# A change to a kernel

A Trainium2 kernel in Tile for eight cores. Each change is traced through the code before it is run; then its result is given, and at the end why.

## The inputs

From the reference program:

~~~python
D_MODEL = 1024
BATCH = 1
SEQ = 256
DEPTH = 1
CHUNK = 64
N_META = 16
Q_BLOCK = 128
ROPE_THETA = 10000.0
NORM_EPS = 1e-6
NEG_INF = -1e30
FOX_HEADS = 8
FOX_HEAD_DIM = 64
DSA_HEADS = 8
Q_RANK = 256
KV_RANK = 128
QK_NOPE_DIM = 64
QK_ROPE_DIM = 32
V_HEAD_DIM = 64
IDX_HEADS = 4
IDX_HEAD_DIM = 64
IDX_ROPE_DIM = 32
IDX_TOPK_MAX = 256
N_EXPERTS = 32
TOP_K = 4
D_EXPERT = D_MODEL
SWIGLU_ALPHA = 1.702
SWIGLU_LIMIT = 7.0
EXPERT_BLOCK = 128
FOX_WIDTH = FOX_HEADS * FOX_HEAD_DIM
DSA_WIDTH = DSA_HEADS * V_HEAD_DIM
IN_SPLITS = (FOX_WIDTH, FOX_WIDTH, FOX_WIDTH, FOX_HEADS, Q_RANK, KV_RANK, QK_ROPE_DIM, IDX_HEAD_DIM, IDX_HEADS, D_MODEL, D_MODEL)
D_IN = sum(IN_SPLITS)
kernel_name = 'hybrid_fox_dsa_moe_meta_layer'
_drawn_inputs = setup_float32
def setup_float32(seed: int = 0) -> dict:
    key = jax.random.key(0)
    ks = jax.random.split(key, 24)
    f32 = jnp.float32
    L = DEPTH
    def nrm(k, shape, scale):
        return jax.random.normal(k, shape, f32) * scale
    def gain(k, shape):
        return 1.0 + 0.02 * jax.random.normal(k, shape, f32)
    return {
        'x': nrm(ks[0], (BATCH, SEQ, D_MODEL), 1.0),
        'meta_tokens': nrm(ks[1], (N_META, D_MODEL), 1.0),
        'norm_mix_g': gain(ks[2], (L, D_MODEL)),
        'w_in': nrm(ks[3], (L, D_MODEL, D_IN), D_MODEL ** -0.5),
        'b_forget': nrm(ks[4], (L, FOX_HEADS), 0.1),
        'q_norm_g': gain(ks[5], (L, Q_RANK)),
        'w_uq': nrm(ks[6], (L, Q_RANK, DSA_HEADS * (QK_NOPE_DIM + QK_ROPE_DIM)), Q_RANK ** -0.5),
        'kv_norm_g': gain(ks[7], (L, KV_RANK)),
        'w_uk': nrm(ks[8], (L, DSA_HEADS, QK_NOPE_DIM, KV_RANK), KV_RANK ** -0.5),
        'w_uv': nrm(ks[9], (L, DSA_HEADS, KV_RANK, V_HEAD_DIM), KV_RANK ** -0.5),
        'w_qidx': nrm(ks[10], (L, Q_RANK, IDX_HEADS * IDX_HEAD_DIM), Q_RANK ** -0.5),
        'kidx_ln_g': gain(ks[11], (L, IDX_HEAD_DIM)),
        'kidx_ln_b': nrm(ks[12], (L, IDX_HEAD_DIM), 0.02),
        'w_branch_a': nrm(ks[13], (L, FOX_WIDTH, D_MODEL), FOX_WIDTH ** -0.5),
        'w_branch_b': nrm(ks[14], (L, DSA_WIDTH, D_MODEL), DSA_WIDTH ** -0.5),
        'w_out': nrm(ks[15], (L, D_MODEL, D_MODEL), D_MODEL ** -0.5),
        'norm_ffn_g': gain(ks[16], (L, D_MODEL)),
        'w_router': nrm(ks[17], (L, D_MODEL, N_EXPERTS), D_MODEL ** -0.5),
        'b_router': nrm(ks[18], (L, N_EXPERTS), 0.01),
        'w_gate_up': nrm(ks[19], (L, N_EXPERTS, D_MODEL, 2 * D_EXPERT), D_MODEL ** -0.5),
        'b_gate_up': nrm(ks[20], (L, N_EXPERTS, 2 * D_EXPERT), 0.01),
        'w_down': nrm(ks[21], (L, N_EXPERTS, D_EXPERT, D_MODEL), D_EXPERT ** -0.5),
        'b_down': nrm(ks[22], (L, N_EXPERTS, D_MODEL), 0.01),
        'norm_final_g': gain(ks[23], (D_MODEL,)),
    }
def setup_float32(seed=0):
    import zlib
    import numpy as np
    out = dict(_drawn_inputs(seed))
    spreads = {}
    factors = {'kv_norm_g': 3.241, 'b_gate_up': 8.0, 'b_down': 8.0, 'norm_final_g': 2.904}
    for name, (base, spread) in spreads.items():
        noise = np.random.default_rng([zlib.crc32(name.encode()), seed]).standard_normal(out[name].shape)
        drawn = base * np.exp(spread * noise) if base else spread * noise
        out[name] = jnp.asarray(drawn.astype(out[name].dtype))
    for name, factor in factors.items():
        out[name] = (out[name] * factor).astype(out[name].dtype)
    return out
def setup_inputs():
    return {k: jnp.asarray(v).astype(jnp.bfloat16) for k, v in setup_float32(0).items()}
~~~

## The kernel

This version passes the check below. Parts that the changes do not touch are left out, as marked.

~~~python
import numpy as np
import ml_dtypes
import concourse.bass as bass
from concourse import mybir
F32 = mybir.dt.float32
F16 = mybir.dt.float16
BF16 = mybir.dt.bfloat16
ALU = mybir.AluOpType
ACT = mybir.ActivationFunctionType
AX = mybir.AxisListType
GROUPS = [list(range(8))]
EPS = 1e-6
NEG = -1e30
CAP = 64
def input_shard_spec():
    ax = ("core_a", "core_b", "hbm")
    return {
        "w_gate_up": (None, ax, None, None),
        "b_gate_up": (None, ax, None),
        "w_down": (None, ax, None, None),
        "w_branch_a": (None, None, ax),
        "w_branch_b": (None, None, ax),
        "w_out": (None, ax, None),
    }
def _tables():
# ... lines 26 to 40 left out
    adm_own = np.tile(np.where(adm[own], 0.0, NEG).astype(np.float32), (1, 4, 1))
    return rope_all, qtab, adm_own
def kernel(tc, ins, outs):
    nc = tc.nc
    V, S, G, PE, SY = nc.vector, nc.scalar, nc.gpsimd, nc.tensor, nc.sync
# ... lines 46 to 56 left out
    c_f32 = nc.inline_tensor(np.concatenate([i128, o128, rmat, np.tile(np.arange(64, dtype=np.float32), (128, 1)),
# ... lines 58 to 63 left out
    for e in range(4):
        for q in range(4):
            e16[4 * e + q, e // 2, q, e % 2] = 1.0
    c_e16 = nc.inline_tensor(e16.reshape(16, -1).astype(bf), name="c_e16")
    x, meta, w_in = ins["x"][0], ins["meta_tokens"], ins["w_in"][0]
    with tc.tile_pool(name="big", bufs=1) as big, tc.psum_pool(name="ps", bufs=8) as pp:
        size = {F32: 4, F16: 2, BF16: 2}
        class Mem:
            def __init__(self, total):
                self.small, self.gaps, self.live, self.pre = 0, [(4096, total)], {}, {}
            def tile(self, shape, dt, name, top=False):
                if name in self.pre:
                    return self.pre.pop(name)
                n = size[dt]
                for d in shape[1:]:
                    n *= d
                n = (n + 31) // 32 * 32
                if n <= 64 and not top:
                    self.small += n
                    assert self.small <= 4096
                    return big.tile(shape, dt, name=name, offset=self.small - n)
                fits = [g for g in self.gaps if g[1] - g[0] >= n]
                assert fits, (name, n, self.gaps, sorted((v, k) for k, v in self.live.items()))
                g = max(fits) if top else min(fits)
                self.gaps.remove(g)
                off = g[1] - n if top else g[0]
                rest = (g[0], off) if top else (off + n, g[1])
                if rest[1] > rest[0]:
                    self.gaps.append(rest)
                assert name not in self.live, name
                self.live[name] = (off, off + n)
                return big.tile(shape, dt, name=name, offset=off)
            def free(self, names):
                for nm in names.split():
                    if nm not in self.live:
                        continue
                    self.gaps.append(self.live.pop(nm))
                self.gaps.sort()
                out = []
                for g in self.gaps:
                    if out and out[-1][1] == g[0]:
                        out[-1] = (out[-1][0], g[1])
                    else:
                        out.append(g)
                self.gaps = out
        mem = Mem(212800)
        pre = {n: mem.tile(sh, dt, n) for n, sh, dt in (
# ... lines 111 to 114 left out
        pre.update({n: mem.tile(sh, dt, n, top=True) for n, sh, dt in (
            ("gu0", [128, 4, 8, 512], BF16), ("gu1", [128, 4, 8, 512], BF16), ("dn0", [128, 8, 1024], BF16),
            ("dn1", [128, 8, 1024], BF16), ("oall", [64, 8, 256], F16), ("oball", [128, 2, 512], F16), ("rcm", [128, 2, 1024], F16))})
        mem.pre = pre
        def ps(shape, dt=F32):
            return pp.tile(shape, dt, name="ps", tag="ps")
        def load(name, shape, dt, src, eng=None):
            t = mem.tile(shape, dt, name=name)
            (eng or SY).dma_start(out=t[:], in_=src)
            return t
        x01 = mem.tile([128, 2, 1024], BF16, name="x01")
        xom = mem.tile([64, 1024], BF16, name="xom")
        cb = load("cb", [128, 256], BF16, c_b16[:, :], S)
        idb, cneg = cb[:, 0:128], cb[:, 128:256]
        for j in range(2):
            SY.dma_start(out=xom[32 + 16 * j:48 + 16 * j, :], in_=x[bass.ds(pid * 16 + 128 * j, 16), :])
            S.dma_start(out=xom[16 * j:16 * j + 16, :], in_=meta[:, :])
        for j in range(2):
            SY.dma_start(out=x01[:, j, :], in_=x[128 * j:128 * j + 128, :])
        gain = mem.tile([18, 128], BF16, name="gain")
        for r, nm in ((0, "norm_mix_g"), (8, "norm_ffn_g"), (16, "q_norm_g")):
# ... lines 136 to 142 left out
        ch = load("ch", [128, 576], F16, c_f16[:, :])
        idh, trih, trii, onesh = ch[:, 0:128], ch[:, 128:256], ch[:, 256:384], ch[:, 384:512]
        selt = ch[:, 512:576].rearrange("p (j c) -> p j c", j=2)
        klg = load("klg", [128, 64], BF16, ins["kidx_ln_g"][0:1, :].to_broadcast([128, 64]), G)
# ... lines 147 to 153 left out
        w_f = mem.tile([128, 8, 193], BF16, name="w_f")
        for i in range(3):
            SY.dma_start(out=w_f[:, :, 64 * i:64 * i + 64], in_=wv[:, :, bass.ds(pid * 64 + 512 * i, 64)])
        SY.dma_start(out=w_f[:, :, 192:193], in_=wv[:, :, bass.ds(pid + 1536, 1)])
        w_uk = load("w_uk", [64, 8, 128], BF16, ins["w_uk"][0].rearrange("h n r -> n h r"))
        w_g = mem.tile([128, 8, 256], BF16, name="w_g")
        SY.dma_start(out=w_g[:, :, 0:128], in_=wv[:, :, bass.ds(pid * 128 + 2028, 128)])
        SY.dma_start(out=w_g[:, :, 128:256], in_=wv[:, :, bass.ds(pid * 128 + 3052, 128)])
        w_uv = load("w_uv", [128, 8, 64], BF16, ins["w_uv"][0].rearrange("h r v -> r h v"))
        wa = load("wa", [64, 8, 128], BF16, ins["w_branch_a"][0].rearrange("(h n) d -> n h d", h=8))
# ... lines 164 to 166 left out
        brt = load("brt", [32, 32], BF16, ins["b_router"][0:1, :].to_broadcast([32, 32]))
        gu_t, dn_t = [], {}
        wgu = ins["w_gate_up"][0]
        wdn = ins["w_down"][0]
        flow = []
        def chunk(out, in_):
            d = SY.dma_start(out=out, in_=in_).ins
            if len(flow) >= 4:
                tc.add_manual_dep(d, flow[-4].name, mybir.DependencyInfo(mybir.DependencyClass.Sync, mybir.DependencyReason.DATA),
                                  reason="bounded weight prefetch")
            flow.append(d)
        def load_gu(e):
            t = mem.tile([128, 4, 8, 512], BF16, name="gu%d" % e, top=True)
            v = wgu[e].rearrange("(k p) (h q f) -> p q k h f", p=128, h=2, q=4)
            for q in range(4):
                for k in (0, 4):
                    for h in range(2):
                        chunk(t[:, q, k:k + 4, 256 * h:256 * h + 256], v[:, q, k:k + 4, h, :])
            gu_t.append(t)
        def load_dn(e):
            t = mem.tile([128, 8, 1024], BF16, name="dn%d" % e, top=True)
            v = wdn[e].rearrange("(k p) f -> p k f", p=128)
            for k in range(8):
                chunk(t[:, k, :], v[:, k, :])
                dn_t[e, k] = t[:, k, :]
        def load_dn23(t):
            v = t[:].rearrange("p q k f -> p (q k f)").rearrange("p (k i d) -> p k i d", k=8, i=2)
            for k in range(8):
                for i in range(2):
                    chunk(v[:, k, i, :], wdn[2 + i].rearrange("(k p) f -> p k f", p=128)[:, k, :])
                    dn_t[2 + i, k] = v[:, k, i, :]
        load_gu(0)
        load_gu(1)
        gfin = mem.tile([128, 256], BF16, name="gfin")
        for g in range(4):
            SY.dma_start(out=gfin[32 * g:32 * g + 32, :], in_=ins["norm_final_g"][256 * g:256 * g + 256].unsqueeze(0).to_broadcast([32, 256]))
        bdn = load("bdn", [32, 1024], BF16, ins["b_down"][0])
        bgu = mem.tile([16, 2, 256], BF16, name="bgu")
        for e in range(4):
            SY.dma_start(out=bgu[4 * e:4 * e + 4], in_=ins["b_gate_up"][0][e].rearrange("(h q f) -> q h f", h=2, q=4))
        e16t = load("e16t", [16, 2, 4, 128], BF16, c_e16[:, :].rearrange("p (a b c) -> p a b c", a=2, b=4))
        load_dn(0)
        load_dn(1)
        pw = mem.tile([128, 8], F32, name="pw")
        V.memset(pw[:], -0.5)
        def rsqrt(out, in_, parts, n):
            G.tensor_tensor(out=out, in0=in_, in1=pw[:parts, :n], op=ALU.pow)
        with tc.manual_schedule(engines={mybir.EngineType.PE}):
            with tc.high_priority():
                pgn = ps([128, 18], BF16)
                PE.transpose(out=pgn[:], in_=gain[:], identity=idb[:18, :18])
                gmf = mem.tile([128, 8], F32, name="gmf")
                V.tensor_copy(out=gmf[:], in_=pgn[:, 0:8])
                gffn = mem.tile([128, 8], BF16, name="gffn")
                V.tensor_copy(out=gffn[:], in_=pgn[:, 8:16])
                qng = mem.tile([128, 2], BF16, name="qng")
                V.tensor_copy(out=qng[:], in_=pgn[:, 16:18])
                xoh = mem.tile([128, 8, 32], F16, name="xoh")
                xol = mem.tile([128, 8, 32], F16, name="xol")
                xoT = mem.tile([128, 8, 32], F32, name="xoT")
                xof = mem.tile([128, 8, 32], F32, name="xof")
                xT = mem.tile([128, 8, 272], BF16, name="xT")
# ... lines 229 to 233 left out
                V.tensor_tensor(out=xol[:], in0=xof[:], in1=xoh[:], op=ALU.subtract)
                S.copy(out=xT[:, :, 0:16], in_=pt[:, :, 0:16])
                for j in range(2):
                    p = ps([128, 8, 128], BF16)
                    for k in range(8):
                        PE.transpose(out=p[:, k, :], in_=x01[:, j, 128 * k:128 * k + 128], identity=idb)
                    if j:
                        V.tensor_copy(out=xT[:, :, 144:272], in_=p[:])
                    else:
                        S.copy(out=xT[:, :, 16:144], in_=p[:])
                last_x = S.copy(out=xoT[:], in_=pt[:, :, 32:64])
            sq = mem.tile([128, 1024], BF16, name="sq")
            ssx = mem.tile([128, 3], F32, name="ssx")
            V.memset(ssx[:], 1024.0)
            with tc.issue_after(last_x.ins):
                for j in range(2):
                    S.activation(out=sq[:], in_=x01[:, j, :], func=ACT.Square, accum_out=ssx[:, j:j + 1])
                S.activation(out=sq[:64], in_=xom[:], func=ACT.Square, accum_out=ssx[:64, 2:3])
            vx = mem.tile([128, 3], F32, name="vx")
            rx = mem.tile([128, 3], F32, name="rx")
            ex_ = mem.tile([128, 3], F32, name="ex_")
            eo = mem.tile([128, 1], F32, name="eo")
            V.memset(eo[:], 0.0)
            def x_scales():
                G.tensor_scalar(out=vx[:], in0=ssx[:], scalar1=1.0 / 1024, scalar2=EPS, op0=ALU.mult, op1=ALU.add)
                G.tensor_scalar(out=ex_[:], in0=vx[:], scalar1=EPS, scalar2=None, op0=ALU.mult)
                G.tensor_scalar(out=eo[32:64], in0=ex_[32:64, 2:3], scalar1=256.0, scalar2=None, op0=ALU.mult)
                rsqrt(rx[:], vx[:], 128, 3)
            x_scales()
            mem.free("x01 xom xof sq")
            with tc.high_priority():
                ki_f = mem.tile([128, 8, 64], F32, name="ki_f")
                ki_s = mem.tile([128, 8, 1], F32, name="ki_s")
                ki_h = mem.tile([128, 8, 64], F16, name="ki_h")
                ki_l = mem.tile([128, 8, 64], F16, name="ki_l")
                V.tensor_tensor(out=ki_f[:], in0=w_s[:, :, 416:480], in1=gmf[:].unsqueeze(2).to_broadcast([128, 8, 64]), op=ALU.mult)
                V.tensor_reduce(out=ki_s[:], in_=ki_f[:], axis=AX.X, op=ALU.add)
                V.scalar_tensor_tensor(out=ki_f[:], in0=ki_s[:].to_broadcast([128, 8, 64]), scalar=-1.0 / 64, in1=ki_f[:], op0=ALU.mult, op1=ALU.add)
                V.tensor_copy(out=ki_h[:], in_=ki_f[:])
                last_fold = V.tensor_tensor(out=ki_l[:], in0=ki_f[:], in1=ki_h[:], op=ALU.subtract)
            A1 = mem.tile([128, 3, 64], F32, name="A1")
            A2 = mem.tile([128, 3, 32], F32, name="A2")
            A3 = mem.tile([128, 3, 64], F32, name="A3")
            A4 = mem.tile([128, 3, 32], F32, name="A4")
            def rows3(ap, n):
                return ap.unsqueeze(1).to_broadcast([128, 3, n])
            for dst, tmp, v in ((A1, A2, klg), (A3, A4, klb)):
# ... lines 281 to 285 left out
            w_qr = mem.tile([128, 2, 256], BF16, name="w_qr")
# ... lines 287 to 290 left out
            w_qs = mem.tile([128, 2, 256], BF16, name="w_qs")
# ... lines 292 to 296 left out
            with tc.high_priority():
# ... lines 298 to 306 left out
                cqf = mem.tile([128, 2, 32], F32, name="cqf")
                cqh = mem.tile([128, 2, 32], F16, name="cqh")
                cql = mem.tile([128, 2, 32], F16, name="cql")
# ... lines 310 to 312 left out
                sqc = mem.tile([128, 2, 32], F32, name="sqc")
# ... lines 314 to 320 left out
                qiT = mem.tile([64, 4, 32], F32, name="qiT")
                qiS = mem.tile([64, 4, 32], F32, name="qiS")
# ... lines 323 to 332 left out
            with tc.issue_after(last_fold.ins):
                wfh = mem.tile([128, 8, 193], F16, name="wfh")
                for k in range(8):
                    V.tensor_scalar(out=wfh[:, k, :], in0=w_f[:, k, :], scalar1=gmf[:, k:k + 1], scalar2=None, op0=ALU.mult)
                w_ck = mem.tile([128, 8, 160], F16, name="w_ck")
# ... lines 338 to 343 left out
            vfox = mem.tile([128, 3, 64], F16, name="vfox")
            V.tensor_tensor(out=vfox[:], in0=pvf[:, :, 0:64], in1=rx[:].unsqueeze(2).to_broadcast([128, 3, 64]), op=ALU.mult)
            zf = mem.tile([128, 3], F32, name="zf")
# ... lines 347 to 352 left out
            with tc.high_priority():
                sqk = mem.tile([128, 128], F32, name="sqk")
                st = mem.tile([128, 2, 3], F32, name="st")
                for j in range(3):
                    S.activation(out=sqk[:, 0:64], in_=pki[:, j, :], func=ACT.Square, accum_out=st[:, 0, j:j + 1])
                kro = mem.tile([128, 3, 64], F32, name="kro")
                ktm = mem.tile([128, 3, 32], F32, name="ktm")
# ... lines 360 to 363 left out
                rr = mem.tile([128, 2, 3], F32, name="rr")
# ... lines 365 to 371 left out
                kiT = mem.tile([64, 272], F32, name="kiT")
                S.copy(out=kiT[:, 0:144], in_=pkT[:, 0:144])
                V.tensor_copy(out=kiT[:, 144:272], in_=pkT[:, 144:272])
                iwq = mem.tile([32, 4], F32, name="iwq")
                S.copy(out=iwq[:], in_=piw[:])
                dw = mem.tile([32, 4, 32], F32, name="dw")
# ... lines 378 to 381 left out
                sqr = mem.tile([128, 4, 32], F32, name="sqr")
# ... lines 383 to 386 left out
                iw = mem.tile([128, 1], F32, name="iw")
                V.tensor_copy(out=iw[:], in_=pw_[:, 0:1])
                fq = mem.tile([128, 1], F32, name="fq")
                V.tensor_scalar(out=fq[:], in0=pw_[:, 1:2], scalar1=1.0 / 256, scalar2=None, op0=ALU.mult)
                rsqrt(fq[:], fq[:], 128, 1)
                nfq = mem.tile([128, 1], F32, name="nfq")
# ... lines 393 to 395 left out
                rl = mem.tile([128, 272], F32, name="rl")
# ... lines 397 to 399 left out
                wf = mem.tile([128, 272], F32, name="wf")
                V.tensor_tensor(out=wf[:], in0=pis[:], in1=admt[:], op=ALU.add)
            with tc.high_priority():
                m8 = mem.tile([128, 8], F32, name="m8")
# ... lines 404 to 406 left out
                sb = mem.tile([128, 272], F32, name="sb")
# ... lines 408 to 410 left out
            for j, n, c0 in tiles:
                dg = mem.tile([128, 128], F32, name="dg%d" % j)
                G.tensor_tensor(out=dg[:n, :n], in0=idf[:n, :n], in1=rx[:n, j:j + 1].to_broadcast([n, n]), op=ALU.mult)
                PE.matmul(out=prb[:, c0:c0 + n], lhsT=onesf[:n, :], rhs=dg[:n, :n], start=True, stop=True)
            rb = mem.tile([128, 272], F32, name="rb")
            S.copy(out=rb[:], in_=prb[:])
            za = mem.tile([128, 3], F32, name="za")
# ... lines 418 to 420 left out
            nlf = mem.tile([128, 3], F32, name="nlf")
            V.scalar_tensor_tensor(out=nlf[:], in0=zf[:], scalar=0.0, in1=za[:], op0=ALU.min, op1=ALU.subtract)
            nlh = mem.tile([128, 2, 3], F16, name="nlh")
# ... lines 424 to 427 left out
            qfT = mem.tile([64, 256], F16, name="qfT")
            kfT = mem.tile([64, 272], F16, name="kfT")
# ... lines 430 to 437 left out
            qrA = mem.tile([32, 8, 32], F32, name="qrA")
            qrB = mem.tile([32, 8, 32], F32, name="qrB")
            qrT = mem.tile([32, 8, 32], F16, name="qrT")
# ... lines 441 to 447 left out
            qn = mem.tile([64, 8, 32], F16, name="qn")
# ... lines 449 to 452 left out
            qlat = mem.tile([128, 8, 32], F16, name="qlat")
# ... lines 454 to 458 left out
            wgh = mem.tile([128, 8, 256], F16, name="wgh")
# ... lines 460 to 462 left out
            for b in range(2):
# ... lines 464 to 466 left out
                z = mem.tile([128, 256], F32, name="gz%d" % b)
                V.tensor_tensor(out=z[:], in0=p[:], in1=rb[:, 16:272], op=ALU.mult)
                g = mem.tile([128, 256], F16, name="sga" if b == 0 else "sgb")
# ... lines 470 to 472 left out
            for j in range(3):
                S.activation(out=sqk[:], in_=pck[:, j, 0:128], func=ACT.Square, accum_out=st[:, 1, j:j + 1])
            V.scalar_tensor_tensor(out=rr[:, 1, :], in0=st[:, 1, :], scalar=1.0 / 128, in1=ex_[:], op0=ALU.mult, op1=ALU.add)
            rsqrt(rr[:, 1, :], rr[:, 1, :], 128, 3)
            ckn = mem.tile([128, 3, 128], F16, name="ckn")
            for j in range(3):
                V.scalar_tensor_tensor(out=ckn[:, j, :], in0=pck[:, j, 0:128], scalar=rr[:, 1, j:j + 1], in1=kvg[:], op0=ALU.mult, op1=ALU.mult)
            kra = mem.tile([128, 3, 32], F32, name="kra")
            krb = mem.tile([128, 3, 32], F32, name="krb")
            krn = mem.tile([128, 3, 32], F16, name="krn")
            krs = mem.tile([128, 3, 32], F32, name="krs")
            S.copy(out=krs[:], in_=pck[:, :, 128:160])
            G.tensor_tensor(out=kra[:], in0=krs[:], in1=ropea[:, :, 0, :], op=ALU.mult)
            G.tensor_tensor(out=krb[:, :, 0:16], in0=krs[:, :, 16:32], in1=ropea[:, :, 1, 0:16], op=ALU.mult)
            G.tensor_tensor(out=krb[:, :, 16:32], in0=krs[:, :, 0:16], in1=ropea[:, :, 1, 16:32], op=ALU.mult)
            G.tensor_tensor(out=kra[:], in0=kra[:], in1=krb[:], op=ALU.add)
            G.tensor_tensor(out=krn[:], in0=kra[:], in1=rx[:].unsqueeze(2).to_broadcast([128, 3, 32]), op=ALU.mult)
            fT = mem.tile([128, 3, 256], F16, name="fT")
            zfx = mem.tile([128, 2], F32, name="zfx")
            nl3 = mem.tile([128, 2, 3, 128], F16, name="nl3")
            G.tensor_copy(out=nl3[:], in_=nlh[:].unsqueeze(3).to_broadcast([128, 2, 3, 128]))
            for a in range(2):
                nk = 144 + 128 * a
                p = ps([128, nk])
                PE.matmul(out=p[:], lhsT=qfT[:, 128 * a:128 * a + 128], rhs=kfT[:, :nk], start=True, stop=False, skip_group_check=True)
                for i in range(2):
                    lb = [nl3[:, i, j, :] for j in range(3)]
                    PE.matmul(out=p[:, 0:16], lhsT=lb[2][:16], rhs=trii[:16, 0:16], start=False, stop=False, skip_group_check=True)
                    PE.matmul(out=p[:, 16:144], lhsT=lb[2][:16], rhs=onesh[:16, :], start=False, stop=False, skip_group_check=True)
                    PE.matmul(out=p[:, 16:144], lhsT=lb[0], rhs=trii, start=False, stop=False, skip_group_check=True)
                    if a:
                        PE.matmul(out=p[:, 144:272], lhsT=lb[2][:16], rhs=onesh[:16, :], start=False, stop=False, skip_group_check=True)
                        PE.matmul(out=p[:, 144:272], lhsT=lb[0], rhs=onesh, start=False, stop=False, skip_group_check=True)
                        PE.matmul(out=p[:, 144:272], lhsT=lb[1], rhs=trii, start=False, stop=False, skip_group_check=True)
                PE.matmul(out=p[:, 16 + 128 * a:nk], lhsT=idb, rhs=cneg, start=False, stop=True, skip_group_check=True)
                mnf = mem.tile([128, 1], F32, name="mnf%d" % a)
                V.tensor_reduce(out=mnf[:], in_=p[:], axis=AX.X, op=ALU.max)
                V.tensor_scalar(out=mnf[:], in0=mnf[:], scalar1=-1.0, scalar2=None, op0=ALU.mult)
                prf = mem.tile([128, nk], F16, name="prf%d" % a)
# ... lines 512 to 525 left out
            oa = mem.tile([64, 256], F16, name="oa")
            S.copy(out=oa[:], in_=poa[:])
            oall = mem.tile([64, 8, 256], F16, name="oall")
            with tc.collective(replica_groups=GROUPS, shared_outs=[oall[:]], sems=1) as cc:
                cc.remote_dma_broadcast_einops(oall[:], oa[:], remote_sem=cc.sems[0], repeat="R p f -> S p R f")
                cc.wait_inc(cc.sems[0], 16, acquire=[oall[:]])
            ckT = mem.tile([128, 272], F16, name="ckT")
            krT = mem.tile([32, 272], F16, name="krT")
            pc = ps([128, 272], F16)
            pk = ps([32, 272], F16)
            for j, n, c0 in tiles:
                PE.transpose(out=pc[:, c0:c0 + n], in_=ckn[:n, j, :], identity=idh[:n, :n])
                PE.transpose(out=pk[:, c0:c0 + n], in_=krn[:n, j, :], identity=idh[:n, :n])
            S.copy(out=ckT[:], in_=pc[:])
            S.copy(out=krT[:], in_=pk[:])
            with tc.high_priority():
                pT = mem.tile([128, 3, 256], F16, name="pT")
                sc = 96 ** -0.5
                for a in range(2):
                    p = ps([128, 272])
                    PE.matmul(out=p[:], lhsT=qlat[:, 4 * a:4 * a + 4, :].rearrange("p h c -> p (h c)"), rhs=ckT[:], start=True, stop=False)
                    PE.matmul(out=p[:], lhsT=qrT[:, 4 * a:4 * a + 4, :].rearrange("p h c -> p (h c)"), rhs=krT[:], start=False, stop=True)
                    sneg = mem.tile([128, 272], F32, name="sneg%d" % a)
                    mn = mem.tile([128, 1], F32, name="mn%d" % a)
                    V.tensor_tensor_reduce(out=sneg[:], in0=p[:], in1=sb[:], scale=-sc, scalar=3e38, op0=ALU.add, op1=ALU.min, accum_out=mn[:])
                    V.tensor_tensor(out=mn[:], in0=mn[:], in1=fq[:], op=ALU.mult)
                    pr = mem.tile([128, 272], F16, name="pr%d" % a)
                    z = mem.tile([128, 1], F32, name="z%d" % a)
# ... lines 554 to 559 left out
                    V.tensor_copy(out=pT[:, 0:2, 128 * a:128 * a + 128], in_=pt[:, 0:2, :])
                    S.copy(out=pT[:16, 2, 128 * a:128 * a + 128], in_=pt[:16, 2, :])
                olT = mem.tile([128, 8, 32], F16, name="olT")
                for a in range(2):
                    pol = ps([128, 128])
                    for i, (j, n, c0) in enumerate(tiles):
                        PE.matmul(out=pol[:], lhsT=ckn[:n, j, :], rhs=pT[:n, j, 128 * a:128 * a + 128], start=(i == 0), stop=(i == 2))
                    S.copy(out=olT[:, 4 * a:4 * a + 4, :].rearrange("p h c -> p (h c)"), in_=pol[:])
                pob = ps([32, 8, 64])
                for h in range(8):
                    PE.matmul(out=pob[:, h, :], lhsT=olT[:, h, :], rhs=w_uv[:, h, :], start=True, stop=True)
                ob = mem.tile([32, 512], F16, name="ob")
                S.copy(out=ob[:], in_=pob[:].rearrange("p h c -> p (h c)"))
            pA = ps([128, 256])
            for h in range(8):
                PE.matmul(out=pA[:], lhsT=wa[:, h, :], rhs=oall[:, h, :], start=(h == 0), stop=(h == 7))
            mA = mem.tile([128, 256], F32, name="mA")
# ... lines 577 to 580 left out
        oball = mem.tile([128, 2, 512], F16, name="oball")
        with tc.collective(replica_groups=GROUPS, shared_outs=[oball[:]], sems=1) as cc:
            cc.remote_dma_broadcast_einops(oball[:], ob[:], remote_sem=cc.sems[0], repeat="R (j q) f -> S (R q) j f", sizes={"q": 16, "j": 2})
            cc.wait_inc(cc.sems[0], 16, acquire=[oball[:]])
# ... lines 585 to 587 left out
        obT = mem.tile([128, 4, 256], F16, name="obT")
        ptb = [ps([128, 2, 2, 128], F16) for _ in range(2)]
        ob4 = oball[:].rearrange("p j (f k) -> p j f k", k=4)
        for k in range(4):
            for j in range(2):
                PE.transpose(out=ptb[k // 2][:, k % 2, j, :], in_=ob4[:, j, :, k], identity=idh)
            if k == 1:
                S.copy(out=obT[:, 0:2, :], in_=ptb[0][:].rearrange("p k j t -> p k (j t)"))
        V.tensor_copy(out=obT[:, 2:4, :], in_=ptb[1][:].rearrange("p k j t -> p k (j t)"))
        pB = ps([128, 256])
        for k in range(4):
            PE.matmul(out=pB[:], lhsT=wb[:, k, :], rhs=obT[:, k, :], start=(k == 0), stop=(k == 3))
        mB = mem.tile([128, 256], F32, name="mB")
        V.tensor_tensor(out=mB[:], in0=pB[:], in1=sg[1][:], op=ALU.mult)
        mg = mem.tile([128, 256], F16, name="mg")
        V.tensor_tensor(out=mg[:], in0=mA[:], in1=mB[:], op=ALU.add)
        mo = mem.tile([128, 2, 1024], F16, name="mo")
        for j in range(2):
            for d in range(2):
                p = ps([128, 512])
                PE.matmul(out=p[:], lhsT=mg[:, 128 * j:128 * j + 128], rhs=wo[:, 512 * d:512 * d + 512], start=True, stop=True)
                if d:
                    S.copy(out=mo[:, j, 512 * d:512 * d + 512], in_=p[:])
                else:
                    V.tensor_copy(out=mo[:, j, 512 * d:512 * d + 512], in_=p[:])
        rcm = mem.tile([128, 2, 1024], F16, name="rcm")
        with tc.collective(replica_groups=GROUPS, shared_outs=[rcm[:]], sems=1) as cc:
            cc.remote_dma_broadcast_einops(rcm[:], mo[:], remote_sem=cc.sems[0], rearrange="R (S q) j f -> S (R q) j f", sizes={"q": 16})
            cc.wait_inc(cc.sems[0], 16, acquire=[rcm[:]])
# ... lines 617 to 621 left out
        h2 = mem.tile([128, 8, 32], F32, name="h2")
        V.tensor_tensor(out=h2[:], in0=pM[:], in1=xoT[:], op=ALU.add)
        mem.free("wo xoT rcm")
        sqh = mem.tile([128, 8, 32], F32, name="sqh")
        S.activation(out=sqh[:], in_=h2[:], func=ACT.Square)
        hn = mem.tile([128, 8, 32], F32, name="hn")
        V.tensor_tensor(out=hn[:], in0=h2[:], in1=gffn[:].unsqueeze(2).to_broadcast([128, 8, 32]), op=ALU.mult)
        hnh = mem.tile([128, 8, 32], F16, name="hnh")
        hnl = mem.tile([128, 8, 32], F16, name="hnl")
        V.tensor_copy(out=hnh[:], in_=hn[:])
        V.tensor_tensor(out=hnl[:], in0=hn[:], in1=hnh[:], op=ALU.subtract)
# ... lines 633 to 635 left out
        rh = mem.tile([32, 1], F32, name="rh")
        V.tensor_scalar(out=rh[:], in0=pS[:], scalar1=1.0 / 1024, scalar2=EPS, op0=ALU.mult, op1=ALU.add)
        rsqrt(rh[:], rh[:], 32, 1)
        pL = ps([32, 32])
        for k in range(8):
            PE.matmul(out=pL[:], lhsT=hnh[:, k, :], rhs=wr[:, k, :], start=(k == 0), stop=False)
        for k in range(8):
            PE.matmul(out=pL[:], lhsT=hnl[:, k, :], rhs=wr[:, k, :], start=False, stop=(k == 7))
        lg = mem.tile([32, 32], F32, name="lg")
        V.scalar_tensor_tensor(out=lg[:], in0=pL[:], scalar=rh[:], in1=brt[:], op0=ALU.mult, op1=ALU.add)
        t8 = mem.tile([32, 8], F32, name="t8")
        V.max(out=t8[:], in_=lg[:])
        t4 = mem.tile([32, 8], F32, name="t4")
        V.memset(t4[:], 3e38)
        V.tensor_copy(out=t4[:, 0:4], in_=t8[:, 0:4])
        lr = mem.tile([32, 32], F32, name="lr")
        V.match_replace(out=lr[:], in_to_replace=t4[:], in_values=lg[:], imm_value=-3e38)
        nm = mem.tile([32, 1], F32, name="nm")
        V.tensor_scalar(out=nm[:], in0=t8[:, 0:1], scalar1=-1.0, scalar2=None, op0=ALU.mult)
        ex = mem.tile([32, 32], F32, name="ex")
        S.activation(out=ex[:], in_=lg[:], func=ACT.Exp, bias=nm[:], scale=1.0)
        gx = mem.tile([32, 32], F32, name="gx")
        zg = mem.tile([32, 1], F32, name="zg")
        V.scalar_tensor_tensor(out=gx[:], in0=lr[:], scalar=-2e38, in1=ex[:], op0=ALU.is_lt, op1=ALU.mult, accum_out=zg[:])
        V.reciprocal(out=zg[:], in_=zg[:])
        hx = mem.tile([32, 1056], F16, name="hx")
        V.tensor_scalar(out=hx[:, 1024:1056], in0=gx[:], scalar1=zg[:], scalar2=None, op0=ALU.mult)
# ... lines 663 to 665 left out
        S.activation(out=hx[:, 0:512], in_=pt[:, 0:512], func=ACT.Copy, scale=rh[:])
        V.tensor_scalar(out=hx[:, 512:1024], in0=pt[:, 512:1024], scalar1=rh[:], scalar2=None, op0=ALU.mult)
        mem.free("hn sqh")
        hall = mem.tile([128, 2, 1056], F16, name="hall")
        with tc.collective(replica_groups=GROUPS, shared_outs=[hall[:]], sems=1) as cc:
            cc.remote_dma_broadcast_einops(hall[:], hx[:], remote_sem=cc.sems[0], repeat="R (j q) f -> S (R q) j f", sizes={"q": 16, "j": 2})
            cc.wait_inc(cc.sems[0], 16, acquire=[hall[:]])
        pG = ps([32, 32], F16)
        PE.transpose(out=pG[:], in_=hx[:, 1024:1056], identity=idh[:32, :32])
        gTt = mem.tile([32, 32], F16, name="gTt")
        V.tensor_copy(out=gTt[:], in_=pG[:])
        pF = ps([128, 256])
        def residual():
            for g in range(4):
                o = pF[32 * g:32 * g + 32, :]
                PE.matmul(out=o, lhsT=gTt[:], rhs=bdn[:, 256 * g:256 * g + 256], start=True, stop=False, skip_group_check=True)
                for i in range(2):
                    PE.matmul(out=o[:, 128 * i:128 * i + 128], lhsT=h2[:, 2 * g + i, :], rhs=idf, start=False, stop=False, skip_group_check=True)
        g4 = mem.tile([128, 2, 4], F32, name="g4")
        V.tensor_copy(out=g4[:], in_=hall[:, :, bass.ds(pid * 4 + 1024, 4)])
        se = mem.tile([128, 2, 4], F16, name="se")
        V.tensor_scalar(out=se[:], in0=g4[:], scalar1=0.0, scalar2=None, op0=ALU.is_gt)
        g4h = mem.tile([128, 2, 4], F32, name="g4h")
        G.tensor_scalar(out=g4h[:], in0=g4[:], scalar1=0.5, scalar2=None, op0=ALU.mult)
        pk4 = ps([128, 2, 4])
        PE.matmul(out=pk4[:, 0, :], lhsT=trih, rhs=se[:, 0, :], start=True, stop=True)
        PE.matmul(out=pk4[:, 1, :], lhsT=onesh, rhs=se[:, 0, :], start=True, stop=False)
        PE.matmul(out=pk4[:, 1, :], lhsT=trih, rhs=se[:, 1, :], start=False, stop=True)
        slot = mem.tile([128, 2, 4], F32, name="slot")
        V.tensor_scalar(out=slot[:], in0=se[:], scalar1=-4096.0, scalar2=4096.0, op0=ALU.mult, op1=ALU.add)
        V.tensor_tensor(out=slot[:], in0=pk4[:], in1=slot[:], op=ALU.add)
        disp = mem.tile([128, 2, 4, 64], F16, name="disp")
        dgt = mem.tile([128, 2, 4, 64], F16, name="dgt")
        xg = mem.tile([128, 2, 8, 128], F16, name="xg")
        dT = mem.tile([128, 2, 256], F16, name="dT")
        ysl = mem.tile([128, 2, 1024], F16, name="ysl")
        ysum = mem.tile([128, 2, 1024], F16, name="ysum")
        mt = {(n, i): mem.tile([128, 256], F16, n + str(i)) for n in ("gg", "tt", "ll", "aa") for i in range(2)}
        macT = mem.tile([128, 2, 8, 128], F16, name="macT")
        def spread():
            for b in range(2):
                for j in range(2):
                    e2 = slice(2 * b, 2 * b + 2)
                    V.tensor_tensor(out=disp[:, j, e2], in0=iot.unsqueeze(1).to_broadcast([128, 2, 64]),
                                    in1=slot[:, j, e2].unsqueeze(2).to_broadcast([128, 2, 64]), op=ALU.is_equal)
            for j in range(2):
                G.tensor_tensor(out=dgt[:, j], in0=disp[:, j], in1=g4h[:, j, :].unsqueeze(2).to_broadcast([128, 4, 64]), op=ALU.mult)
        def gather(b):
            for h in range(2):
                p = ps([128, 4, 128])
                for i in range(4):
                    k = 4 * h + i
                    for j in range(2):
                        PE.matmul(out=p[:, i, :], lhsT=hall[:, j, 128 * k:128 * k + 128],
                                  rhs=disp[:, j, 2 * b:2 * b + 2, :].rearrange("p e s -> p (e s)"), start=(j == 0), stop=(j == 1))
                if h:
                    S.copy(out=xg[:, b, 4:8, :], in_=p[:])
                else:
                    V.tensor_copy(out=xg[:, b, 0:4, :], in_=p[:])
        def gates_t():
            for b in range(2):
                p = ps([128, 256], F16)
                for j in range(2):
                    PE.transpose(out=p[:, 128 * j:128 * j + 128], in_=dgt[:, j, 2 * b:2 * b + 2, :].rearrange("p e s -> p (e s)"), identity=idh)
                S.copy(out=dT[:, b, :], in_=p[:])
        def bias(b, q):
            p = ps([128, 2, 256])
            PE.matmul(out=p[:].rearrange("p h f -> p (h f)"), lhsT=e16t[:, b, q, :], rhs=bgu[:].rearrange("p h f -> p (h f)"),
                      start=True, stop=False, skip_group_check=True)
            return p
        def gate_up(b, q, p=None):
            p = p or bias(b, q)
            for k in range(8):
                for i in range(2):
                    PE.matmul(out=p[64 * i:64 * i + 64], lhsT=xg[:, b, k, 64 * i:64 * i + 64], rhs=gu_t[2 * b + i][:, q, k, :].rearrange("p (h f) -> p h f", h=2),
                              start=False, stop=(k == 7), skip_group_check=True)
            gg, tt, ll, aa = (mt[n, q % 2] for n in ("gg", "tt", "ll", "aa"))
            V.tensor_scalar(out=gg[:], in0=p[:, 0], scalar1=7.0, scalar2=None, op0=ALU.min)
            S.activation(out=tt[:], in_=gg[:], func=ACT.Tanh, scale=0.851)
            V.tensor_scalar(out=ll[:], in0=p[:, 1], scalar1=7.0, scalar2=-7.0, op0=ALU.min, op1=ALU.max)
            V.scalar_tensor_tensor(out=gg[:], in0=ll[:], scalar=1.0, in1=gg[:], op0=ALU.add, op1=ALU.mult)
            V.scalar_tensor_tensor(out=aa[:], in0=tt[:], scalar=1.0, in1=gg[:], op0=ALU.add, op1=ALU.mult)
        def turn(b, q):
            p = ps([128, 2, 128], F16)
            for i in range(2):
                PE.transpose(out=p[:, i, :], in_=mt["aa", q % 2][:, 128 * i:128 * i + 128], identity=idh)
            S.copy(out=macT[:, b, 2 * q:2 * q + 2, :], in_=p[:])
        def down(py, b, ks):
            for k in ks:
                for d in range(2):
                    for i in range(2):
                        PE.matmul(out=py[d][64 * i:64 * i + 64, :], lhsT=macT[:, b, k, 64 * i:64 * i + 64],
                                  rhs=dn_t[2 * b + i, k][:, 512 * d:512 * d + 512], start=(k == 0), stop=(k == 7), skip_group_check=True)
        def pair(b, p0, hooks):
            for q in range(4):
                gate_up(b, q, p0 if q == 0 else None)
                if q:
                    turn(b, q - 1)
                if q in hooks:
                    hooks[q]()
            py = [ps([128, 512]) for _ in range(2)]
            down(py, b, range(6))
            turn(b, 3)
            down(py, b, range(6, 8))
            S.copy(out=ysl[:, b, 0:512], in_=py[0][:])
            V.tensor_copy(out=ysl[:, b, 512:1024], in_=py[1][:])
        spread()
        p0 = bias(0, 0)
        gather(0)
        pair(0, p0, {0: lambda: gather(1), 1: gates_t})
        load_dn23(gu_t[0])
        mem.free("gu1")
        pair(1, None, {})
        for d in range(2):
            for j in range(2):
                p = ps([128, 512])
                for b in range(2):
                    PE.matmul(out=p[:], lhsT=dT[:, b, 128 * j:128 * j + 128], rhs=ysl[:, b, 512 * d:512 * d + 512], start=(b == 0), stop=(b == 1))
                if d:
                    S.copy(out=ysum[:, j, 512 * d:512 * d + 512], in_=p[:])
                else:
                    V.tensor_copy(out=ysum[:, j, 512 * d:512 * d + 512], in_=p[:])
        residual()
        yrc = mem.tile([128, 2, 1024], F16, name="yrc")
        with tc.collective(replica_groups=GROUPS, shared_outs=[yrc[:]], sems=1) as cc:
            cc.remote_dma_broadcast_einops(yrc[:], ysum[:], remote_sem=cc.sems[0], rearrange="R (S q) j f -> S (R q) j f", sizes={"q": 16})
            cc.wait_inc(cc.sems[0], 16, acquire=[yrc[:]])
        for g in range(4):
            for j in range(2):
                PE.matmul(out=pF[32 * g:32 * g + 32, :], lhsT=selt[:, j, :], rhs=yrc[:, j, 256 * g:256 * g + 256], start=False, stop=(j == 1), skip_group_check=True)
        sf = mem.tile([128, 1], F32, name="sf")
        fjunk = mem.tile([128, 256], F32, name="fjunk")
        S.activation(out=fjunk[:], in_=pF[:], func=ACT.Square, accum_out=sf[:])
        pz = ps([128, 1])
        PE.matmul(out=pz[:], lhsT=rmf, rhs=sf[:], start=True, stop=True)
        rf = mem.tile([128, 1], F32, name="rf")
        V.tensor_scalar(out=rf[:], in0=pz[:], scalar1=1.0 / 1024, scalar2=EPS, op0=ALU.mult, op1=ALU.add)
        rsqrt(rf[:], rf[:], 128, 1)
        fo = mem.tile([128, 256], BF16, name="fo")
        V.scalar_tensor_tensor(out=fo[:], in0=pF[:], scalar=rf[:], in1=gfin[:], op0=ALU.mult, op1=ALU.mult)
        fall = mem.tile([128, 8, 256], BF16, name="fall")
        with tc.collective(replica_groups=GROUPS, shared_outs=[fall[:]], sems=1) as cc:
            cc.remote_dma_broadcast_einops(fall[:], fo[:], remote_sem=cc.sems[0], repeat="R p f -> S p R f")
            cc.wait_inc(cc.sems[0], 16, acquire=[fall[:]])
        ov = outs[0][0].rearrange("(j r q) (g f) -> g j q r f", j=2, r=8, g=4)
        for g in range(4):
            for j in range(2):
                p0 = 32 * g + 16 * j
                (SY, S)[j].dma_start(out=ov[g, j], in_=fall[p0:p0 + 16, :, :])
~~~

## The check

Each version is built for the chip and then run in the instruction-level simulator with its race detector on. The run must end, and the outputs must be finite and agree with the reference within bounds. A version can fail by a data race, a semaphore race, a deadlock, NaN or inf, wrong values, a read of memory that it has not written, or a refusal by the build. The simulator fills memory that was never written with NaN and refuses most reads of bytes that still belong to an earlier tile. Tile gives a tile its slot at its first write; tiles of one tag take their slots in the order in which the code first writes them, while other ready work may be reordered; a deadlock over slots is found when the kernel is built.

## Change 1, to the kernel above

~~~diff
--- before.py
+++ after.py
@@ -3,6 +3,7 @@
 import concourse.bass as bass
 from concourse import mybir
 F32 = mybir.dt.float32
+I32 = mybir.dt.int32
 F16 = mybir.dt.float16
 BF16 = mybir.dt.bfloat16
 ALU = mybir.AluOpType
@@ -67,7 +68,7 @@
     c_e16 = nc.inline_tensor(e16.reshape(16, -1).astype(bf), name="c_e16")
     x, meta, w_in = ins["x"][0], ins["meta_tokens"], ins["w_in"][0]
     with tc.tile_pool(name="big", bufs=1) as big, tc.psum_pool(name="ps", bufs=8) as pp:
-        size = {F32: 4, F16: 2, BF16: 2}
+        size = {F32: 4, I32: 4, F16: 2, BF16: 2}
         class Mem:
             def __init__(self, total):
                 self.small, self.gaps, self.live, self.pre = 0, [(4096, total)], {}, {}
@@ -687,13 +688,15 @@
         V.tensor_scalar(out=se[:], in0=g4[:], scalar1=0.0, scalar2=None, op0=ALU.is_gt)
         g4h = mem.tile([128, 2, 4], F32, name="g4h")
         G.tensor_scalar(out=g4h[:], in0=g4[:], scalar1=0.5, scalar2=None, op0=ALU.mult)
-        pk4 = ps([128, 2, 4])
+        pk4 = ps([128, 3, 4])
         PE.matmul(out=pk4[:, 0, :], lhsT=trih, rhs=se[:, 0, :], start=True, stop=True)
         PE.matmul(out=pk4[:, 1, :], lhsT=onesh, rhs=se[:, 0, :], start=True, stop=False)
         PE.matmul(out=pk4[:, 1, :], lhsT=trih, rhs=se[:, 1, :], start=False, stop=True)
+        for j in range(2):
+            PE.matmul(out=pk4[:, 2, :], lhsT=onesh, rhs=se[:, j, :], start=(j == 0), stop=(j == 1))
         slot = mem.tile([128, 2, 4], F32, name="slot")
         V.tensor_scalar(out=slot[:], in0=se[:], scalar1=-4096.0, scalar2=4096.0, op0=ALU.mult, op1=ALU.add)
-        V.tensor_tensor(out=slot[:], in0=pk4[:], in1=slot[:], op=ALU.add)
+        V.tensor_tensor(out=slot[:], in0=pk4[:, 0:2], in1=slot[:], op=ALU.add)
         disp = mem.tile([128, 2, 4, 64], F16, name="disp")
         dgt = mem.tile([128, 2, 4, 64], F16, name="dgt")
         xg = mem.tile([128, 2, 8, 128], F16, name="xg")
@@ -710,6 +713,12 @@
                                     in1=slot[:, j, e2].unsqueeze(2).to_broadcast([128, 2, 64]), op=ALU.is_equal)
             for j in range(2):
                 G.tensor_tensor(out=dgt[:, j], in0=disp[:, j], in1=g4h[:, j, :].unsqueeze(2).to_broadcast([128, 4, 64]), op=ALU.mult)
+        def most_tokens():
+            most = mem.tile([1, 1], F32, name="most")
+            mosti = mem.tile([1, 1], I32, name="mosti")
+            V.tensor_reduce(out=most[:], in_=pk4[0:1, 2, :], axis=AX.X, op=ALU.max)
+            V.tensor_copy(out=mosti[:], in_=most[:])
+            return nc.values_load(mosti[0:1, 0:1], min_val=0, max_val=256)
         def gather(b):
             for h in range(2):
                 p = ps([128, 4, 128])
@@ -733,11 +742,11 @@
             PE.matmul(out=p[:].rearrange("p h f -> p (h f)"), lhsT=e16t[:, b, q, :], rhs=bgu[:].rearrange("p h f -> p (h f)"),
                       start=True, stop=False, skip_group_check=True)
             return p
-        def gate_up(b, q, p=None):
+        def gate_up(b, q, w, p=None):
             p = p or bias(b, q)
             for k in range(8):
                 for i in range(2):
-                    PE.matmul(out=p[64 * i:64 * i + 64], lhsT=xg[:, b, k, 64 * i:64 * i + 64], rhs=gu_t[2 * b + i][:, q, k, :].rearrange("p (h f) -> p h f", h=2),
+                    PE.matmul(out=p[64 * i:64 * i + 64], lhsT=xg[:, b, k, 64 * i:64 * i + 64], rhs=w[i][:, q, k, :].rearrange("p (h f) -> p h f", h=2),
                               start=False, stop=(k == 7), skip_group_check=True)
             gg, tt, ll, aa = (mt[n, q % 2] for n in ("gg", "tt", "ll", "aa"))
             V.tensor_scalar(out=gg[:], in0=p[:, 0], scalar1=7.0, scalar2=None, op0=ALU.min)
@@ -756,9 +765,9 @@
                     for i in range(2):
                         PE.matmul(out=py[d][64 * i:64 * i + 64, :], lhsT=macT[:, b, k, 64 * i:64 * i + 64],
                                   rhs=dn_t[2 * b + i, k][:, 512 * d:512 * d + 512], start=(k == 0), stop=(k == 7), skip_group_check=True)
-        def pair(b, p0, hooks):
+        def pair(b, p0, hooks, w):
             for q in range(4):
-                gate_up(b, q, p0 if q == 0 else None)
+                gate_up(b, q, w, p0 if q == 0 else None)
                 if q:
                     turn(b, q - 1)
                 if q in hooks:
@@ -769,23 +778,46 @@
             down(py, b, range(6, 8))
             S.copy(out=ysl[:, b, 0:512], in_=py[0][:])
             V.tensor_copy(out=ysl[:, b, 512:1024], in_=py[1][:])
+        def combine(add):
+            for d in range(2):
+                for j in range(2):
+                    p = ps([128, 512])
+                    for b in range(2):
+                        PE.matmul(out=p[:], lhsT=dT[:, b, 128 * j:128 * j + 128], rhs=ysl[:, b, 512 * d:512 * d + 512], start=(b == 0), stop=(b == 1))
+                    o = ysum[:, j, 512 * d:512 * d + 512]
+                    if add:
+                        V.tensor_tensor(out=o, in0=o, in1=p[:], op=ALU.add)
+                    elif d:
+                        S.copy(out=o, in_=p[:])
+                    else:
+                        V.tensor_copy(out=o, in_=p[:])
         spread()
         p0 = bias(0, 0)
         gather(0)
-        pair(0, p0, {0: lambda: gather(1), 1: gates_t})
+        pair(0, p0, {0: lambda: gather(1), 1: gates_t}, gu_t[0:2])
+        most = most_tokens()
         load_dn23(gu_t[0])
         mem.free("gu1")
-        pair(1, None, {})
-        for d in range(2):
-            for j in range(2):
-                p = ps([128, 512])
+        pair(1, None, {}, gu_t[2:4])
+        combine(False)
+        residual()
+        def more(r):
+            with tc.If(most > CAP * r):
+                V.tensor_scalar(out=slot[:], in0=slot[:], scalar1=-float(CAP), scalar2=None, op0=ALU.add)
+                spread()
+                gates_t()
                 for b in range(2):
-                    PE.matmul(out=p[:], lhsT=dT[:, b, 128 * j:128 * j + 128], rhs=ysl[:, b, 512 * d:512 * d + 512], start=(b == 0), stop=(b == 1))
-                if d:
-                    S.copy(out=ysum[:, j, 512 * d:512 * d + 512], in_=p[:])
-                else:
-                    V.tensor_copy(out=ysum[:, j, 512 * d:512 * d + 512], in_=p[:])
-        residual()
+                    for i in range(2):
+                        v = wgu[2 * b + i].rearrange("(k p) (h q f) -> p q k h f", p=128, h=2, q=4)
+                        for q in range(4):
+                            for h in range(2):
+                                SY.dma_start(out=gu_t[2 + i][:, q, :, 256 * h:256 * h + 256], in_=v[:, q, :, h, :])
+                    gather(b)
+                    pair(b, None, {}, gu_t[2:4])
+                combine(True)
+                if r < 3:
+                    more(r + 1)
+        more(1)
         yrc = mem.tile([128, 2, 1024], F16, name="yrc")
         with tc.collective(replica_groups=GROUPS, shared_outs=[yrc[:]], sems=1) as cc:
             cc.remote_dma_broadcast_einops(yrc[:], ysum[:], remote_sem=cc.sems[0], rearrange="R (S q) j f -> S (R q) j f", sizes={"q": 16})
~~~

### Trace

1. The hunks, in order.
 - Header: adds the name `I32`.
 - `size` gains `I32: 4`, read only by `Mem.tile`.
 - `pk4` grows from [128,2,4] to [128,3,4] F32, still one "ps" bank. Two matmuls write row 2, and `slot` now reads `pk4[:, 0:2]`.
 - `most_tokens`: new tiles `most` (F32) and `mosti` (I32), a reduce out of PSUM, a copy, and `nc.values_load`.
 - `gate_up` and `pair` take the weight list `w`.
 - `combine(add)` replaces the inline loop into `ysum`.
 - Main sequence: `most_tokens()` after pair 0, `residual()` after `combine(False)`, then `more(1)` with three nested `tc.If` blocks that rerun slot, spread, gates_t, weight DMAs, gather, pair and combine.

2. PSUM shape and accumulation in `pk4`. Row 2 ends at byte 48 of a 2 KiB bank. The five matmuls in code order are: row 0 start and stop; row 1 start; row 1 stop; row 2 start (j=0); row 2 stop (j=1). Does the row 2 start spoil another group? The Trainium skill's PSUM page says a start clears the bits of the whole bank in the written quadrants, not the data. By then row 1 has finished, so its sums stay. Could row 2's start be placed between row 1's two matmuls? All five write one bank of the one tile `pk4`, where Tile gives two TensorE instructions queue order, so they keep code order; PE completes matmuls in program order. Rows 0 and 1 keep their values.

3. What row 2 holds. `onesh` is used as the all-ones lhsT (its table is in lines left out, but row 1 already uses it to add tile 0's total). Hence row 2 = sum over 128 partitions of `se[:,0]` plus `se[:,1]`, the token count of each of four local experts, identical in every partition. Reading `pk4[0:1, 2, :]` is enough. The range 0..256 matches `min_val=0, max_val=256`.

4. Operands of `most_tokens`. VectorE may read PSUM, with one tensor input, F32 at byte offset 32. The output is [1,1] F32 in SBUF. `tensor_copy` casts integers up to 256 exactly to I32. Both tiles have n = 4 rounded to 32, so they take 64 bytes from the small area, capped at 4096. Printed small tiles number a little over forty, nearly all of 32 bytes, near 1.4 KiB; the left-out allocations prevent an exact sum, but the margin is large.

5. Does the longer life of `pk4` exhaust the eight PSUM slots? Its last reader now comes after pair(0) in the code. Held meanwhile: `pk4`, plus p0 and two gather tiles; then per trip one gate_up tile and one turn tile, with gather(1) or a gates tile by hooks; last, two `py` and the turn tile. `pF` has no slot yet, since its first write is in `residual()`. Each of those tiles has readers written before the code that needs a replacement, independent of `most`. In the worst in-order view four or five are needed at once, and prefetch waits for releases. The reduce itself depends only on `pk4`, so it can also run early. No cycle.

6. Weight lists. Trip b=0: `gu_t[0:2]` is gu0 and gu1, the old `gu_t[2*0+i]`. Trip b=1: `gu_t[2:4]`, where the old code indexed 2 and 3 at the same time. The calls that append 2 and 3 are in lines left out; the old use in pair 1 required them to be there by then. `load_dn23(gu_t[0])` still overwrites gu0 only after pair(0)'s reads.

7. `combine(False)`: for d=0, VectorE copies; for d=1, ScalarE copies; j and b are as before. The removed block carried no explicit wait. `residual()` follows as before and opens `pF`, in a bank of its own, so later starts in other banks do not clear its bits. `pF` remains live across the conditional: seven slots remain for the inside, and pair needs at most a few.

8. Are the bytes read inside the conditional still owned? `hall`, `disp`, `dgt`, `xg`, `dT`, `ysl`, `mt`, `macT`, `bgu`, `e16t`, dn0, dn1 and the dn2/dn3 views in gu0 are needed. The code from `spread()` onward is all printed, and its only free is `mem.free("gu1")`. gu1 is not touched inside: weights go to `gu_t[2 + i]` for both b. `yrc`, `fjunk` and `fall` come after and may take gu1's place, whose last reader is pair(0). Nothing stale is read.

9. The DMA inside: destination `gu_t[2 + i][:, q, :, 256*h:...]` is [128,8,256]; source `v[:, q, :, h, :]` is [128,8,256]. Rows are 512 bytes contiguous. For b=0 it overwrites experts 2 and 3 after pair(1)'s reads; for b=1 it reloads 2 and 3 after round pair(0)'s reads. Tile tracks these read-then-write pairs, and the bounded `flow` chain is bypassed without effect on data.

10. Values in a taken round. Round r=1: `slot` falls by 64; token rank 64..127 maps to 0..63, earlier ranks go negative, unselected ones are at least 4096-192. `iot` matches 0..63 only. Rounds 2 and 3 reach rank 255, so 256 tokens are covered. Empty slots carry bias output but a zero row in `dT`. `combine(True)` adds SBUF F16 `ysum` and one PSUM operand, which is legal. Rounds nest properly: count above 128 implies above 64.

11. Is a branch taken with these inputs? The mean is 256*4/32 = 32 tokens per expert, and the earlier version with 64 slots agreed with the reference, so overflow is at most improbable. Either outcome is right by step 10. Cores may branch differently, yet no collective lies inside; the `yrc` exchange follows on every core.

12. Does the register load order itself? `mosti` is written by VectorE under that name before `nc.values_load` reads it, and Tile generates the semaphores for tracked tiles and for blocks under `tc.If`. Could it hang an engine? It depends only on `se` and `pk4`, not on pair(1). The Trainium skill does not say how `values_load` is implemented; a builder refusal of nested blocks cannot be shown from these lines.

13. Weighing. No step ended in a fault. The riskiest access is the late read of `pk4` through `V.tensor_reduce(out=most[:], in_=pk4[0:1, 2, :], ...)` feeding control flow; it is closed by the tile staying live to that reader and by slots sufficing. Remaining doubt lies in the conditional machinery. The expected result is a pass.

Verdict before the run: it passes the check (chance of passing: 75 in 100).

### Result

The version deadlocked.

~~~text
concourse.bass_interp.DeadlockException: Deadlock detected!
Tile ps_1547 (needed by I-1539, BassTileConditionalBlock from kernel.py::805) is waiting for a slot of tag 'ps' (without tag= or offset=, a tile's tag is its name) of pool 'ps' (bufs=8); only 1 of that tag's slots is held (by ps_1104), but this control-flow block can't start until as many are free as its body uses.
If the tiles on a line above must be live at the same time, raise bufs= for their tag or give some of them another tag.
Core 0, ins I-2718, InstRemoteDMABroadcastHostgenTriggerAnt from kernel.py::823 deadlocked waiting for instruction I-2714, InstTensorTensor from kernel.py::789 to complete in instruction I-2718
Core 0, ins I-2718, InstRemoteDMABroadcastHostgenTriggerAnt from kernel.py::823 deadlocked waiting for instruction I-1918, InstTensorTensor from kernel.py::789 to complete in instruction I-2718
Core 0, ins I-2718, InstRemoteDMABroadcastHostgenTriggerAnt from kernel.py::823 deadlocked waiting
~~~

## Trying a fix

The message says that the block of line 805, the outer `tc.If`, waits for 'ps' slots while one alone, of the 8, is held, by ps_1104. As the message puts it, this block can't start until as many 'ps' slots are free as its body uses. With seven free this one cannot start, so the body uses all eight. The holder must be `pF`: `residual()` writes it first before `more(1)`, and its last readers are the Square and `fo` after the `yrc` exchange. All other 'ps' tiles written before the block have their last reader before it, `pk4` included. The block waits for `pF`, `pF` for `yrc`, and the send of line 823 for `ysum` from line 789 inside the block. The change set this off by putting `more(1)` after `residual()`. A repair can leave no 'ps' tile live across the block; eight banks allow no ninth slot. The message is cut at its end.

~~~diff
--- before.py
+++ after.py
@@ -801,5 +801,4 @@
         pair(1, None, {}, gu_t[2:4])
         combine(False)
-        residual()
         def more(r):
             with tc.If(most > CAP * r):
@@ -819,4 +818,5 @@
                     more(r + 1)
         more(1)
+        residual()
         yrc = mem.tile([128, 2, 1024], F16, name="yrc")
         with tc.collective(replica_groups=GROUPS, shared_outs=[yrc[:]], sems=1) as cc:
~~~

`pF` gets its slot at its first write, now after every 'ps' tile of the block, so all eight can become free for the outer block. Each inner block comes after `combine(True)`, whose tiles have all been read by then. `gTt`, `bdn`, `h2` and `idf` are not overwritten in the block, and `pF` keeps its order of matmuls. The space total is unchanged. The remaining risk is a fault in the nested blocks or the register load that the deadlock hid. Chance of passing: 77 in 100.

The patched version passed the check.

The run confirms the cause: once `residual()` follows `more(1)`, the block gets its slots, and no second fault shows. The patch cures the cycle and keeps the whole change. It gives up issuing the `residual()` matmuls before the block. No printed place needs the same mend. The pass does not show that any core took a round, so the values of one are not proven; the patched version was not run on a chip.

## Why change 1 failed

The rule comes from the message: a `tc.If` starts only when all the slots that its body uses, and that its own tiles do not already hold, are free. One round writes 30 `ps` tiles and three nested rounds 90, against `bufs=8`. The starting kernel held `pF` across the exchange too, but had no conditional. The build stops while the instructions are being ordered, so no program exists and nothing reaches a chip.

The trace in hindsight. Step 7 went wrong, with the right fact in hand: "`pF` remains live across the conditional: seven slots remain for the inside, and pair needs at most a few." It assumed that tiles inside `tc.If` take slots one at a time, as the code outside does, whereas a Tile `If` is scheduled as one discrete unit. Counting the body's `ps` calls would have warned that the body may use every slot; the refusal with seven free, and the pass of the patched version, confirm it.

Step 5's peak of four or five concerned only code outside the conditional, so it could not answer this.

Step 12 asked about a hang but looked only at the inputs of `values_load`, and never followed `pF`'s release through `yrc` and `ysum` back into the block. Step 13 inherited the gap by naming `pk4` as the riskiest tile; its last reader comes before the block.

To carry over. When a kernel gains a `tc.If`, or a tile's life is stretched across one, list every pool tile written before the block and read after it but not used inside it, and compare the free slots of its tag with all the slots the body uses, not with its peak of live tiles. Then check whether the held tile's release depends on something the block produces.
